# A change to a kernel

A Trainium2 kernel in Tile. Each change is traced through the code before it is run; then its result is given, and at the end why.

## The inputs

From the reference program:

~~~python
D_MODEL = 1024
BATCH = 1
SEQ = 1024
DEPTH = 1
N_HEADS_A = 4
HEAD_QK = 64
HEAD_V = 2 * HEAD_QK
ATTN_WIDTH = N_HEADS_A * HEAD_V
Q_BLOCK = 128
CONV_WIDTH = 512
CONV_KERNEL = 31
Q_COLS = N_HEADS_A * 2 * HEAD_QK
K_COLS = N_HEADS_A * 2 * HEAD_QK
V_COLS = ATTN_WIDTH
GLU_COLS = 2 * CONV_WIDTH
GATE_COLS = 2 * D_MODEL
IN_COLS = Q_COLS + K_COLS + V_COLS + GLU_COLS + GATE_COLS
D_FF = ((8 * D_MODEL + 3 * 256 - 1) // (3 * 256)) * 256
N_BUCKETS = 32
MAX_EXACT = 16
MAX_DISTANCE = 128
EPS = 1e-6
NEG_INF = -1e30
kernel_name = 'hybrid_diffattn_conformer_adaln_block'
_first_inputs = setup_inputs
_narrow_inputs = setup_inputs
~~~

The reference program's inputs, by name, type and shape:

~~~text
x: float32 [1, 1024, 1024]
c: float32 [1, 1024]
w_ada: float32 [1, 1024, 6144]
b_ada: float32 [1, 6144]
norm1_g: float32 [1, 1024]
norm2_g: float32 [1, 1024]
final_g: float32 [1024]
w_in: float32 [1, 1024, 4608]
lambda_q1: float32 [1, 64]
lambda_k1: float32 [1, 64]
lambda_q2: float32 [1, 64]
lambda_k2: float32 [1, 64]
rel_bias: float32 [32, 4]
attn_sub_g: float32 [1, 128]
w_o_attn: float32 [1, 512, 1024]
conv_w: float32 [1, 31, 512]
conv_b: float32 [1, 512]
conv_ln_g: float32 [1, 512]
conv_ln_b: float32 [1, 512]
w_o_conv: float32 [1, 512, 1024]
b_o_conv: float32 [1, 1024]
w_out: float32 [1, 1024, 1024]
w_ffn_in: float32 [1, 1024, 5632]
w_ffn_out: float32 [1, 2816, 1024]
~~~

## The kernel

This version passes the check below. Parts that the changes do not touch are left out, as marked.

~~~python
import math
from contextlib import ExitStack
from functools import partial
import concourse.bass as bass
import concourse.tile as tile
from concourse import mybir
from concourse.masks import make_identity
from concourse._compat import with_exitstack
F32 = mybir.dt.float32
F32R = mybir.dt.float32r
AF = mybir.ActivationFunctionType
ALU = mybir.AluOpType
AX = mybir.AxisListType
P = 128
S = 1024
D = 1024
KD = D // P
KH = KD // 2
# ... lines 19 to 23 left out
NFF = DFF // P
# ... lines 25 to 27 left out
HB = 512
# ... lines 29 to 63 left out
OCH = False
WA = (0, 0, 0, 0, 4, 4, 5, 5, 7)
AO = (0, 0, 1, 0, 0, 0, 2, 0)
AW = ((1, 0, 0, 1, 0, 7, 3, 0), (0, 0, 0, 0, 0, 0, 0, 0))
NWB = 10
# ... lines 69 to 72 left out
GP = 3
# ... lines 74 to 81 left out
O_CB = 72
O_LNG = 76
# ... lines 84 to 89 left out
def tile_hybrid_block(ctx: ExitStack, tc: tile.TileContext, xT, vecs, cvec, lamv, relb, bsel, bmask, jrev,
# ... lines 91 to 110 left out
    V, A, T, G = Engine(nc.vector), Engine(nc.scalar), Engine(nc.tensor), nc.gpsimd
# ... lines 112 to 115 left out
    wp = ctx.enter_context(tc.tile_pool(name="wp", bufs=2))
    tp = ctx.enter_context(tc.tile_pool(name="tp", bufs=4))
    sp = ctx.enter_context(tc.tile_pool(name="sp", bufs=NSLOT))
    dp = ctx.enter_context(tc.tile_pool(name="dp", bufs=1, space=bass.MemoryType.DRAM))
    def slot(name, dt=F32):
        return sp.tile([P, S], dt, tag="s4", name=name)
    def t2(name, dt=F32):
        return tp.tile([P, HB], dt, tag="t2", name=name)
# ... lines 124 to 128 left out
    def hf_sl(hf):
        return slice(hf * HB, (hf + 1) * HB)
    def split_hi(dst, src, scale=1.0):
        return A.activation(dst, src, AF.Copy, scale=scale)
    def split(hi, lo, src):
        split_hi(hi, src)
        V.tensor_tensor(out=lo, in0=src, in1=hi.bitcast(F32), op=ALU.subtract)
    def modulate(hi, lo, tmp, x, rstd, scale, shift):
        V.scalar_tensor_tensor(out=tmp, in0=x, scalar=scale, in1=rstd, op0=ALU.mult, op1=ALU.mult)
        A.activation(hi, tmp, AF.Identity, bias=shift)
        V.scalar_tensor_tensor(out=lo, in0=tmp, scalar=shift, in1=hi.bitcast(F32), op0=ALU.add, op1=ALU.subtract)
    class Weights:
        def __init__(self, src, n, name):
            self.src, self.n, self.name = src, n, name
        def load(self):
            self.raw = wp.tile([P, D], F32, tag="wraw", name=f"wr_{self.name}")
            if len(self.src.shape) == 3:
                k = self.src.shape[0]
                nc.sync.dma_start(self.raw[:, :self.n].rearrange("p (a n) -> p a n", a=k),
                                  self.src.rearrange("a p n -> p a n"))
            else:
                nc.sync.dma_start(self.raw[:, :self.n], self.src)
        def high(self):
            self.hi = wp.tile([P, D], F32R, tag="whi", name=f"wh_{self.name}")
            split_hi(self.hi[:, :self.n], self.raw[:, :self.n])
        def low(self):
            self.lo = wp.tile([P, D], F32R, tag="wlo", name=f"wl_{self.name}")
            V.tensor_tensor(out=self.lo[:, :self.n], in0=self.raw[:, :self.n], in1=self.hi.bitcast(F32)[:, :self.n],
                            op=ALU.subtract)
# ... lines 158 to 175 left out
    def sum_squares(st, m, src, n=KD, dve=False, one=False):
        sq = t2("sq")[:, 0:st.shape[-1]]
        if dve:
            last = V.tensor_tensor(out=sq, in0=src, in1=src, op=ALU.mult)
        else:
            last = A.activation(sq, src, AF.Square)
# ... lines 182 to 190 left out
    def rstd_from(pss, scale, after=None, new=None):
        if after is not None:
            table("natural_log", after)
        rs = []
        for ps in pss:
            r = (new or t2)("rstd")[:, 0:ps.shape[-1]]
            rs.append(r)
            lns = A.activation(r, ps, AF.Ln, bias=eps, scale=scale)
        with tc.issue_after(lns.ins):
            for r in rs:
                A.activation(r, r, AF.Exp, scale=-0.5)
        return rs
    def col(g, k):
        return cols[:, g * KD + k:g * KD + k + 1]
    def ada_sum(g, k, ch, run=lambda f, *a, **kw: f(*a, **kw)):
        i = g * KD + k
        run(V.tensor_tensor_reduce, out=ch, in0=ch, in1=crow, scale=1.0, scalar=bada[:, i:i + 1], op0=ALU.mult,
            op1=ALU.add, accum_out=col(g, k))
# ... lines 209 to 213 left out
    def ada_fetch(pool, tag, bufs=1):
# ... lines 215 to 218 left out
    def ada_step(pool, n=1, fixed=False):
        for _ in range(n):
            if ada_in:
                (g, k), ch, tag = ada_in.pop(0)
                if fixed:
                    with tc.issue_after(V.last.ins):
                        ada_sum(g, k, ch)
                else:
                    ada_sum(g, k, ch)
                if pool is not None:
                    ada_fetch(pool, *tag)
    def conv_steps(p, n):
        cv.append(u[p])
        cw = O_CW + p * CONV
        bias = vec[:, O_CB + p:O_CB + p + 1]
        def tap(s):
            return vec[:, cw + CONV - 1 - s:cw + CONV - s]
        for a in range(S - n, -1, -n):
            src = u[p]
# ... lines 238 to 270 left out
    bsum = small[:, 12:12 + KH]
# ... lines 272 to 279 left out
        V.tensor_scalar(out=bada[:, g * KD:(g + 1) * KD], in0=bada[:, g * KD:(g + 1) * KD], scalar1=1.0, scalar2=None,
                        op0=ALU.add)
# ... lines 282 to 293 left out
        return psG.tile([P, HB], F32, tag="G", name=name)
    with tc.tile_pool(name="psS", bufs=2, space=bass.MemoryType.PSUM) as psS, \
            tc.tile_pool(name="psT", bufs=2, space=bass.MemoryType.PSUM) as psT:
        def bankT(name):
            return psT.tile([P, HB], F32, tag="T", name=name)
        def rms_stat(get, dve=False):
# ... lines 300 to 336 left out
        with tc.tile_pool(name="st", bufs=2) as st:
# ... lines 338 to 362 left out
                    raw = wp.tile([P, D], F32, tag="wraw", name="wqk")
# ... lines 364 to 404 left out
            act(A.activation, r0, ps, AF.Ln, bias=eps, scale=1.0 / D)
            act(A.activation, r0, r0, AF.Exp, scale=-0.5)
# ... lines 407 to 410 left out
            hs = hf_sl(0)
            def xn(k):
                if k < KD:
                    vec_(V.tensor_tensor, out=xs[k], in0=xs[k], in1=r0, op=ALU.mult)
            def lo0(k):
                vec_(V.tensor_tensor, out=hlo[k][:, hs], in0=xs[k], in1=hhi[k].bitcast(F32)[:, hs], op=ALU.subtract)
# ... lines 417 to 421 left out
            for k in range(KD):
                act(A.activation, xs[k], xs[k], AF.Identity, bias=col(0, k), scale=col(1, k))
# ... lines 424 to 426 left out
                if k % 2 == 0 and k + 2 < KD:
                    wvr.append(wv_load(k + 2))
# ... lines 429 to 445 left out
                vt = [(slice(t * P, (t + 1) * P), vps[t // 2][:, hf_sl(t % 2)]) for t in range(4)]
# ... lines 447 to 453 left out
                for i in range(QS[k - 1] if k else 0, QS[k]):
                    ks = slice(i * P, (i + 1) * P)
                    for j, w in enumerate(wqk):
                        mm3(gps[j], w[0][:, ks], w[1][:, ks], hhi[i][:, 0:HB], hlo[i][:, 0:HB], i == 0, i == KD - 1)
                for i in range(len(xs1), X1[k]):
                    xs1.append(xtile(i, 1))
            vf.extend(slot(f"vf{h}") for h in range(H))
            for t in range(4):
                evac_v(vps[t // 2][:, hf_sl(t % 2)], t)
# ... lines 463 to 468 left out
            for k in range(KD):
                ks = slice(k * P, (k + 1) * P)
                for j, w in enumerate(wqk):
                    mm3(gps[j], w[0][:, ks], w[1][:, ks], hhi[k][:, HB:S], hlo[k][:, HB:S], k == 0, k == KD - 1)
                for t in range(4, 8):
                    tcs = slice(t * P, (t + 1) * P)
                    mm3(vps[t // 2 - 2][:, hf_sl(t % 2)], hhi[k][:, tcs], hlo[k][:, tcs], wvh[k], wvl[k],
# ... lines 476 to 478 left out
            for t in range(4, 8):
                evac_v(vps[t // 2 - 2][:, hf_sl(t % 2)], t)
# ... lines 481 to 486 left out
        for j in range(2):
            V.tensor_tensor(out=lt[:, 2 * j, :], in0=lt[:, 2 * j, :], in1=lt[:, 2 * j + 1, :], op=ALU.mult)
            V.tensor_reduce(out=le[:, j:j + 1], in_=lt[:, 2 * j, :], axis=AX.X, op=ALU.add)
        A.activation(le, le, AF.Exp)
        V.tensor_tensor(out=nlam, in0=le[:, 0:1], in1=le[:, 1:2], op=ALU.subtract)
        V.tensor_scalar(out=nlam, in0=nlam, scalar1=LAM_INIT, scalar2=-1.0, op0=ALU.add, op1=ALU.mult)
        V.tensor_scalar(out=g08, in0=vec[:, O_SUBG:O_SUBG + 1], scalar1=(1.0 - LAM_INIT) * 2.0 ** -32, scalar2=None,
                        op0=ALU.mult)
# ... lines 495 to 502 left out
        V.tensor_tensor(out=bm[:H, 0:384], in0=bps[:H, 0:384], in1=bm[:H, 0:384], op=ALU.add)
# ... lines 504 to 516 left out
        class Proj:
            def __init__(self, col, begin, evac):
                self.begin, self.evac = begin, evac
                self.w = Weights(w_in[col], D, f"in{col}")
            def step(self, s):
# ... lines 522 to 527 left out
                mm3(self.ps, self.w.hi[:, ks], self.w.lo[:, ks], hhi[k][:, hf_sl(hf)], hlo[k][:, hf_sl(hf)],
# ... lines 529 to 531 left out
        def copy_half(ps, t, hf):
            A.activation(t[:, hf_sl(hf)], ps, AF.Copy)
# ... lines 534 to 540 left out
        def k_proj(h):
            def begin():
                qks[h].extend(k_tiles(h))
                return qks[h]
            return Proj(H + h, begin, evac_k)
        def lin_proj(p):
            def begin():
                u.append(slot(f"u{p}"))
# ... lines 549 to 555 left out
        def ga_proj(m):
            def begin():
                y.append(slot(f"y{m}"))
# ... lines 559 to 561 left out
        for h in range(H):
            work.extend([lin_proj(h), gate_proj(h)])
            work.extend([q_proj(h + 1), k_proj(h + 1)] if h < H - 1 else [ga_proj(m) for m in range(NGA)])
        pos = [0, 0]
        def project(n):
            for _ in range(n):
# ... lines 568 to 570 left out
                if i + 1 < len(work):
                    nxt = work[i + 1].w
                    if s_ == WL[0]:
                        nxt.load()
                    if s_ == WL[1]:
                        nxt.high()
                    if s_ == WL[2]:
                        nxt.low()
                work[i].step(s_)
                pos[:] = (i, s_ + 1) if s_ < 2 * KD - 1 else (i + 1, 0)
        class Softmax:
            def __init__(self, h, i, qk):
                self.h, self.i, self.qk, self.n = h, i, qk, (i + 1) * P
                st = tp.tile([P, 16], F32, tag="mn", name="mn", bufs=4)
                self.mn, self.ls = st[:, 0:4], st[:, 4:6]
# ... lines 586 to 588 left out
            def scores(self, j, ps):
                q, kd, kl = self.qk[0][j], self.qk[1][j], self.qk[2][j]
                qs = slice(self.i * P, (self.i + 1) * P)
                for c0 in range(0, self.n, HB):
                    cs = slice(c0, min(self.n, c0 + HB))
                    T.matmul(ps[:, cs], q[:, qs], kd[:, cs], start=True, stop=False)
                    T.matmul(ps[:, cs], q[:, qs], kl[:, cs], start=False, stop=True)
            def softmax(self, j, ps, e):
                mn, n, w0 = self.mn, self.n, self.w0
                init = mn[:, 2 + j:3 + j] if self.i >= 2 else 3.0e38
                V.tensor_tensor_reduce(out=ps[:, w0:n], in0=ps[:, w0:n], in1=self.bw, scale=1.0, scalar=init,
                                       op0=ALU.add, op1=ALU.min, accum_out=mn[:, j:j + 1])
                A.activation(e[:, :n], ps[:, :n], AF.Exp, bias=mn[:, j:j + 1], scale=-1.0,
                             accum_out=self.ls[:, j:j + 1])
            def run(self, j):
                mn, w0 = self.mn, self.w0
                if self.n > HB:
# ... lines 606 to 610 left out
                    self.es.append(e)
                elif j == 0:
                    pt = psS.tile([P, S], F32, tag="S", name="sc")
                    et = wt.tile([P, S], F32, tag="e", name="e", bufs=4)
                    pss = [pt[:, hf_sl(j)] for j in range(2)]
                    self.es = [et[:, hf_sl(j)] for j in range(2)]
# ... lines 617 to 623 left out
        def weights(es, ls, n):
            V.reciprocal(ls, ls)
            if n >= E2A:
                V.tensor_tensor(out=ls[:, 1:2], in0=ls[:, 1:2], in1=nlam, op=ALU.mult)
                A.activation(es[1][:, :n], es[1][:, :n], AF.Copy, scale=ls[:, 1:2])
            else:
                V.tensor_scalar(out=es[1][:, :n], in0=es[1][:, :n], scalar1=ls[:, 1:2], scalar2=nlam, op0=ALU.mult,
                                op1=ALU.mult)
            V.scalar_tensor_tensor(out=es[0][:, :n], in0=es[0][:, :n], scalar=ls[:, 0:1], in1=es[1][:, :n],
                                   op0=ALU.mult, op1=ALU.add)
            return es[0]
        def turn(jp, t, ws):
            last = t == jp
            wps = bankT("wps")
            for kb in (2 * t, 2 * t + 1):
                for qi in range(2):
# ... lines 640 to 642 left out
                    if last and kb == 2 * jp + 1:
                        c0 = 2 * P
                    T.transpose(wps[:, c0:c0 + P], ws[qi][:, kb * P:(kb + 1) * P], ident)
            n = 3 * P if last else 4 * P
            th, tl = (wt.tile([P, n], F32R, tag=f"wt{n}", name=nm, bufs=2 if last else 6) for nm in ("wth", "wtl"))
# ... lines 648 to 662 left out
        class Norm:
            sc = 2.0 ** (10 - 7 - 64)
            def __init__(self, h, hf):
                self.af = aT[h][:, hf_sl(hf)]
            def square(self):
                self.sq = t2("asq")
                A.activation(self.sq, self.af, AF.Square, scale=2.0 ** -5)
            def rsqrt(self):
# ... lines 671 to 673 left out
                A.activation(self.r, self.ps, AF.Ln, bias=eps64, scale=self.sc)
                A.activation(self.r, self.r, AF.Exp, scale=-0.5)
                self.last = A.activation(self.sq, self.r, AF.Square)
            def newton(self):
                V.scalar_tensor_tensor(out=self.sq, in0=self.ps, scalar=heps, in1=self.sq, op0=ALU.add, op1=ALU.mult)
                A.activation(self.sq, self.sq, AF.Copy, bias=1.5, scale=-0.5 * self.sc)
            def scale(self):
                V.tensor_tensor(out=self.r, in0=self.r, in1=self.sq, op=ALU.mult)
                V.scalar_tensor_tensor(out=self.r, in0=self.ps, scalar=SQ_MAX, in1=self.r, op0=ALU.is_lt, op1=ALU.mult)
                V.scalar_tensor_tensor(out=self.af, in0=self.af, scalar=g08, in1=self.r, op0=ALU.mult, op1=ALU.mult)
        conv_pool.append(wt)
# ... lines 685 to 687 left out
        for h in range(H):
            aT.append(slot(f"a{h}"))
            vh = slot(f"vh{h}", F32R)
            vl = slot(f"vl{h}", F32R)
# ... lines 692 to 702 left out
            def C_(n):
                if n and convs:
                    ntaps[0] += n
                    with tc.issue_after(V.last.ins):
# ... lines 707 to 714 left out
            def T_(jp, *ts):
                for t in ts:
                    tw.setdefault(jp, []).append(turn(jp, t, (wf[2 * jp], wf[2 * jp + 1])))
            def V_(jp):
                av_pair(h, jp, tw[jp], vh, vl)
            def W_(hf):
                split(vh[:, hf_sl(hf)], vl[:, hf_sl(hf)], vf[h][:, hf_sl(hf)])
            def Y_(hf, stage):
                if stage == 0:
                    nm[hf] = Norm(h, hf)
                (nm[hf].square, nm[hf].rsqrt, nm[hf].newton, nm[hf].scale)[stage]()
            def G_(stage):
                if stage == 0:
                    assert pos[0] > 4 * h + 1
                    with tc.issue_after(nm[0].last.ins):
# ... lines 730 to 732 left out
                else:
# ... lines 734 to 736 left out
                    G_.last = V.tensor_tensor(out=u[h], in0=u[h], in1=gts[h], op=ALU.mult)
                    if h < NCA:
                        convs.append(conv_steps(h, HB))
            steps = dict(F=F_, C=C_, S=S_, N=N_, T=T_, V=V_, W=W_, Y=Y_, G=G_)
            for x in PLAN[h].split():
                steps[x[0]](*[int(a) for a in x[1:].split(",")])
            gated = G_.last
# ... lines 744 to 746 left out
    with tc.tile_pool(name="ps2", bufs=6, space=bass.MemoryType.PSUM) as ps2, ExitStack() as fxs:
# ... lines 748 to 751 left out
        def bank(name):
            return ps2.tile([P, HB], F32, tag="B", name=name)
        conv_pool[0] = sx
        convs.extend(conv_steps(p, S) for p in range(NCA, NCV))
        class ConvNorm:
            def means(self):
# ... lines 758 to 760 left out
                for p in range(1, NCV):
                    V.tensor_tensor(out=acc, in0=cv[0] if p == 1 else acc, in1=cv[p], op=ALU.add)
                self.acc = acc
            def center(self):
                for hf in range(2):
                    ps = bankG("mu")
                    T.matmul(ps, ones, self.acc[:, hf_sl(hf)], start=True, stop=True)
                    mu = t2("mu")
                    A.activation(mu, ps, AF.Copy, scale=1.0 / (NCV * P))
                    for p in range(NCV):
                        cf = cv[p][:, hf_sl(hf)]
                        V.tensor_tensor(out=cf, in0=cf, in1=mu, op=ALU.subtract)
            def squares(self):
                self.sqs = []
                for hf in range(2):
                    for p in range(NCV):
                        sq = t2("csq")
                        self.last = A.activation(sq, cv[p][:, hf_sl(hf)], AF.Square)
                        if p:
                            V.tensor_tensor(out=self.sqs[hf], in0=self.sqs[hf], in1=sq, op=ALU.add)
                        else:
                            self.sqs.append(sq)
            def scales(self):
# ... lines 784 to 786 left out
                self.rs = rstd_from(pvs, 1.0 / (NCV * P), self.last)
            def finish(self):
                for p in range(NCV):
                    for hf in range(2):
                        cf = cv[p][:, hf_sl(hf)]
                        V.tensor_tensor(out=cf, in0=cf, in1=self.rs[hf], op=ALU.mult)
                for p in range(NCV):
                    ch, cl = slot(f"cvh{p}", F32R), slot(f"cvl{p}", F32R)
                    cacts.append((ch, cl))
                    A.activation(cv[p], cv[p], AF.Silu, bias=vec[:, O_LNB + p:O_LNB + p + 1],
                                 scale=vec[:, O_LNG + p:O_LNG + p + 1])
# ... lines 798 to 804 left out
        def ga(m, w, low):
            y.append(xslot(f"y{m}"))
            for hf in range(2):
                ps = (bankG if m == NGA else bank)("ga")
                gemm_half(ps, w, hacts, hf)
                A.activation(y[m][:, hf_sl(hf)], ps, AF.Sigmoid)
                advance(convs, CG[hf])
                if hf == 0:
                    low()
                    if m == NGA:
                        split_a(range(AS, H))
        def oa(m0, w, low):
            for i, m in enumerate((m0, m0 + 1)):
                for hf in range(2):
                    ps = bank("oa")
                    gemm_half(ps, [t[:, i * HB:(i + 1) * HB] for t in w], aacts, hf)
                    V.tensor_tensor(out=y[m][:, hf_sl(hf)], in0=ps, in1=y[m][:, hf_sl(hf)], op=ALU.mult)
                    advance(convs, CO[i])
                    if i == 0 and hf == 1:
                        low()
        def gc(m, w, low):
            sgcs.append(slot(f"sgc{m}"))
            for hf in range(2):
                f = stages.get((m, hf))
                if f == cn.finish:
                    low()
                    low = lambda: None
# ... lines 832 to 835 left out
                A.activation(sgcs[m][:, hf_sl(hf)], ps, AF.Sigmoid)
                advance(convs, CG[hf])
                if hf == 0:
                    low()
                ada_step(sx, AG[2 * m + hf], True)
        jobs = [(ga, m, Weights(w_in[GA + m], D, f"ga{m}")) for m in range(NGA, KD)]
        for m in range(0, KD, 2):
            i = [j[1] for j in jobs].index(m + 1) + 1
            jobs.insert(i + OAD if m + 2 < KD else len(jobs), (oa, m, Weights(w_oa[m:m + 2], D, f"oa{m}")))
        jobs.extend((gc, m, Weights(w_in[GA + KD + m], D, f"gc{m}")) for m in range(KD))
# ... lines 846 to 848 left out
        jobs[1][2].load()
        jobs[1][2].high()
        aacts = []
        def split_a(hs):
            for h in hs:
                aacts.append((slot(f"ah{h}", F32R), slot(f"al{h}", F32R)))
                split(*aacts[h], aT[h])
        split_a(range(AS))
        def run(jobs):
            for i, (job, m, w) in enumerate(jobs):
                nxt = jobs[i + 1] if i + 1 < len(jobs) else None
                if nxt and i:
                    nxt[2].load()
                    nxt[2].high()
                low = nxt[2].low if nxt else lambda: None
                if job == oc and m == 0:
                    in_order(OCH, (T, V))
                job(m, (w.hi, w.lo), low)
        yacts = []
        x1 = []
        h2acts = []
        def oc(m0, w, low):
            for i, m in enumerate((m0, m0 + 1)):
                yh = slot(f"yh{m}", F32R)
                yl = slot(f"yl{m}", F32R)
                yacts.append((yh, yl))
                for hf in range(2):
                    hs = hf_sl(hf)
                    sg = sgcs[m][:, hs]
                    ps = bank("oc")
                    gemm_half(ps, [t[:, i * HB:(i + 1) * HB] for t in w], cacts, hf)
                    V.scalar_tensor_tensor(out=sg, in0=ps, scalar=vec[:, O_BOC + m:O_BOC + m + 1],
                                           in1=sg, op0=ALU.add, op1=ALU.mult)
                    V.tensor_tensor(out=sg, in0=y[m][:, hs], in1=sg, op=ALU.add)
                    split(yh[:, hs], yl[:, hs], sg)
                    if i == 0 and hf == 1:
                        low()
                ada_step(sx, AO[m], OCH)
        class Norm2:
            def __init__(self, hf):
                self.hs = hf_sl(hf)
                self.one = hf == 0
            def add(self, m):
                self.sq = t2("sq")
                last = A.activation(self.sq, x1[m][:, self.hs], AF.Square)
                if m == 0:
                    self.acc = self.sq
                elif m < KD - 1 or self.one:
                    V.tensor_tensor(out=self.acc, in0=self.acc, in1=self.sq, op=ALU.add)
                if m == KD - 3:
                    self.last = last
            def stat(self):
                st = bankG("st2")
                T.matmul(st, ones, self.acc, start=True, stop=self.one)
                if not self.one:
                    T.matmul(st, ones, self.sq, start=False, stop=True)
                self.r = rstd_from([st], 1.0 / D, self.last)[0]
            def scale(self, m):
                x = x1[m][:, self.hs]
                V.scalar_tensor_tensor(out=x, in0=x, scalar=col(4, m), in1=self.r, op0=ALU.mult, op1=ALU.mult)
            def shift(self, m):
                x = x1[m][:, self.hs]
                A.activation(x, x, AF.Identity, bias=col(3, m))
            def apply(self, m):
                self.scale(m)
                self.shift(m)
        norms = [Norm2(hf) for hf in range(2)]
        x1_d = dp.tile([KD, P, S], F32, name="x1_d")
        g_d = dp.tile([NFF, P, S], F32, name="g_d")
        gs_d = dp.tile([NST * 7, P, S], F32R, name="gs_d")
        acts = {}
        fx, ada_last = [], []
        def fslot(name, dt=F32):
            return fx[0].tile([P, S], dt, tag="raw", name=name, bufs=2)
        def act_block(name, j, src):
            t = slot(f"{name}_{j}", F32R)
            acts.setdefault(name, []).append(t)
            split(t[:, :HB], t[:, HB:], src)
        def apply0(m):
            norms[0].apply(m)
            act_block("A11" if m < KH else "A12", m % KH, x1[m][:, :HB])
        def wo(i, w, low):
            hf, m = divmod(i, KD)
            hs = hf_sl(hf)
            if i == 0:
                ada_step(None, len(ada_in), OCH)
                sxs.close()
                fx.append(fxs.enter_context(tc.tile_pool(name="fx", bufs=1)))
                for _ in range(2):
                    ada_fetch(fx[0], "raw", 2)
            if hf == 0:
# ... lines 940 to 945 stand in the diff
                norms[0].stat()
            V.scalar_tensor_tensor(out=x1[m][:, hs], in0=ps, scalar=col(2, m), in1=x1[m][:, hs],
# ... lines 948 to 957 stand in the diff
                for n in range(LEAD):
                    prepare(n)
        class Pair:
            PRODUCTS = (("A11", "B11", "X"), ("S1", "T1", "Z"), ("S2", "T2", "X"), ("S4", "B22", "Z"),
                        ("S3", "T3", "X"), ("A12", "B21", "Y"), ("A22", "T4", "X"))
            n = HB
            def __init__(self, i):
                self.i = i
                self.up = i % 2 == 1
                self.f = i // 2 * 2
                self.w, self.banks, self.kept = {}, {}, {}
            def shape(self, ap):
                return ap
            def raw(self, odd):
                if odd:
                    return fx[0].tile([P, D], F32, tag="raw", name="rawu", bufs=2)
                return wp.tile([P, D], F32, tag="wraw", name="rawg")
            def load(self):
                raw = []
                for n in range(2):
                    raw.append(self.raw(self.up))
                    nc.sync.dma_start(raw[n], w_fi[self.f + n + (NFF if self.up else 0)])
                (b11, b21), (b12, b22) = ((t[:, :HB], t[:, HB:]) for t in raw)
                self.b = dict(B11=b11, B21=b21, B12=b12, B22=b22)
            def source(self, name):
                b, n = self.b, self.n
                if name == "T1":
                    self.t = fx[0].tile([P, S], F32, tag="tt", name="tt", bufs=2)
                if name[0] == "T":
                    b[name] = self.shape(self.t[:, n:2 * n] if name == "T3" else self.t[:, :n])
                    x, y = dict(T1=("B12", "B11"), T2=("B22", "T1"), T3=("B22", "B12"), T4=("B21", "T2"))[name]
                    V.tensor_tensor(out=b[name], in0=b[x], in1=b[y], op=ALU.subtract)
                return b[name]
            def prepare(self, p):
                self.low(self.high(p))
            def high(self, p):
                name = self.PRODUCTS[p][1]
                src = self.b[name] if name in self.b else self.source(name)
# ... lines 996 to 1004 stand in the diff
                return acts[name]
            def product(self, p, part=None):
                an, bn, x = self.PRODUCTS[p]
                part = part or range(self.n // P)
                if part[0] == 0:
                    self.first = x not in self.banks
                first = self.first
                if first and part[0] == 0:
                    self.banks[x] = bank("f" + x.lower())
                w = self.w[bn]
                for k in part:
                    a = self.blocks(an)[k]
                    ks = slice(k * P, (k + 1) * P)
                    ls = slice(self.n + k * P, self.n + (k + 1) * P)
                    mm3(self.banks[x], w[:, ks], w[:, ls], a[:, :HB], a[:, HB:], first and k == 0,
                        k == self.n // P - 1, skip_group_check=not first)
            def keep(self, name, x):
                self.kept[name] = t2("kept" + name)
                A.activation(self.kept[name], self.banks[x], AF.Copy)
            def out(self, hf, n, x, kept=None):
                sg = hidden[self.f + n] = hidden.get(self.f + n) or slot(f"g{self.f + n}")
                sg, ps = sg[:, hf_sl(hf)], self.banks[x]
                if not self.up:
                    if kept:
                        V.tensor_tensor(out=sg, in0=ps, in1=self.kept[kept], op=ALU.add)
                    A.activation(sg, sg if kept else ps, AF.Silu)
                    return
                if kept:
                    t = self.kept[kept]
                    V.tensor_tensor(out=t, in0=ps, in1=t, op=ALU.add)
                    ps = t
                V.tensor_tensor(out=sg, in0=ps, in1=sg, op=ALU.mult)
            def evacuate(self, p):
                if p == 0:
                    self.keep("a", "X")
                elif p == 1:
                    self.keep("c", "Z")
                elif p == 2:
                    self.keep("b", "X")
                elif p == 3:
                    self.out(0, 1, "Z", "b")
                elif p == 4:
                    self.out(1, 1, "X", "c")
                    self.store(1)
                elif p == 5:
                    self.out(0, 0, "Y", "a")
                else:
                    self.out(1, 0, "X")
                    self.store(0)
            def store(self, n):
                f = self.f + n
                if self.up and f // 2 not in STR and f < NFF - 2:
                    G.dma_start(g_d[f], hidden[f])
        class Group(Pair):
            n = GP * P
# ... lines 1060 to 1065 left out
            def load(self):
                b = []
                for n in range(2):
                    raw = self.raw(self.up)
                    c0 = 2 * P * STR[0] + self.g * 2 * self.n
                    nc.sync.dma_start(raw[:, :2 * self.n], w_fo[self.m + n][:, c0:c0 + 2 * self.n])
                    t = raw[:, :2 * self.n].rearrange("p (a h n) -> p h a n", h=2, n=P)
                    b.append((t[:, 0], t[:, 1]))
                (b11, b21), (b12, b22) = b
                self.b = dict(B11=b11, B21=b21, B12=b12, B22=b22)
            def blocks(self, name):
                return gacts[self.g][name]
            def evacuate(self, p):
                hf, n, x = self.OUT[p]
                t = x1[self.m + n][:, hf_sl(hf)]
                V.scalar_tensor_tensor(out=t, in0=self.banks[x], scalar=col(5, self.m + n), in1=t, op0=ALU.mult,
                                       op1=ALU.add)
        def g_steps(i):
            a11, a21 = (hidden[2 * i][:, hf_sl(hf)] for hf in range(2))
            a12, a22 = (hidden[2 * i + 1][:, hf_sl(hf)] for hf in range(2))
            def step(name, src, x=None, y=None, op=ALU.subtract):
                def f():
                    t = src
                    if x is not None:
                        t = src if src is not None else t2("gs1")
                        V.tensor_tensor(out=t, in0=x, in1=y, op=op)
                    if name in ("A11", "S1", "S4"):
                        b = slot("gst", F32R)
                    else:
                        b = fx[0].tile([P, D], F32R, tag="wb", name="gstw", bufs=NWB - 4)
                    split_hi(b[:, :HB], t)
                    def rest():
                        V.tensor_tensor(out=b[:, HB:], in0=t, in1=b[:, :HB].bitcast(F32), op=ALU.subtract)
                        G.dma_start(gs_d[(i - STR[0]) * 7 + GB.index(name)], b)
                    return rest
                return f
            return [step("A12", a12), step("A22", a22), step("A11", a11), step("S1", None, a21, a22, ALU.add),
                    step("S3", a21, a11, a21), step("S2", a11, a22, a21), step("S4", a12, a12, a11)]
        hidden = {}
        pairs = [Pair(i) for i in range(NFF)]
        order = [(pairs[j], p) for p in (0, 5, 1, 2, 3, 4, 6) for j in range(2)]
        order += [(g, p) for g in pairs[2:] for p in range(7)]
        nblock, nfx = [0], [NWB - 4]
        def weight_block():
            n = nblock[0] % (nfx[0] + 4)
            nblock[0] += 1
            if n < nfx[0]:
                return fx[0].tile([P, D], F32R, tag="wb", name="wb", bufs=NWB - 4)
            return wp.tile([P, D], F32R, tag="whi" if n % 2 else "wlo", name="wbp")
# ... lines 1115 to 1124 stand in the diff
                    if 0 <= i - k < KH:
# ... lines 1126 to 1144 stand in the diff
            split_hi(t[:, :HB], src)
# ... lines 1146 to 1163 stand in the diff
        in_order(True, (T, V, A))
        for m in range(WA[KD], KD):
            apply0(m)
        two = pairs[:2]
        V.tensor_tensor(out=bsum, in0=cols[:, 3 * KD:3 * KD + KH], in1=cols[:, 3 * KD + KH:4 * KD], op=ALU.add)
        def products(p):
            for k in range(KH):
                for g in two:
                    g.product(p, (k,))
        def evacuations(p):
# ... lines 1174 to 1210 stand in the diff
        evacuations(6)
        prepare(16)
        nprep = 17
        gacts = {}
        x1 = []
        ORDER = [a for a, b, x in Pair.PRODUCTS]
        wanted = [(g, name, k) for g in range(NST // GP) for name in ORDER for k in range(GP)]
        def fetch_blocks(group, n):
            while n and wanted and wanted[0][0] == group:
                n -= 1
                g, name, k = wanted.pop(0)
                if GP * ORDER.index(name) + k in ((2, 3), (3, 4), (5, 6))[g]:
                    t = fx[0].tile([P, D], F32R, tag="wb", name="gbw", bufs=NWB - 4)
                else:
                    t = slot("gb", F32R)
                nc.gpsimd.dma_start(t, gs_d[(g * GP + k) * 7 + GB.index(name)])
                gacts.setdefault(g, {}).setdefault(name, []).append(t)
        def x1r():
            x1.append(slot(f"x1r{len(x1)}"))
            with tc.issue_after(T.last.ins):
                nc.sync.dma_start(x1[-1], x1_d[len(x1) - 1])
        seq = pairs + [Group(i) for i in range(NST // GP * KD // 2)]
        order += [(g, p) for g in seq[NFF:] for p in range(7)]
        late = []
        for n, (g, p) in enumerate(order):
            if n < 14:
                continue
            i = n // 7
            first = i < NFF
            if p == (1 if first else 3) and i + 2 < len(seq):
                seq[i + 2].load()
            g.product(p)
            if first and g.up and p == 4 and g.i // 2 in STR:
                late = g_steps(g.i // 2)
            lows = []
            for _ in range(2):
                if nprep < len(order) and nprep <= n + (LEAD if n < 16 else LEAD - 1 if nprep < 7 * NFF else LEAD2):
                    nfx[0] = NWB - 6 if nprep < 7 * NFF else 2
                    h = order[nprep][0]
                    lows.append(partial(h.low, h.high(order[nprep][1])))
                    nprep += 1
            if late:
                lows.append(late.pop(0)())
            g.evacuate(p)
            for f in lows:
                f()
            if first:
                if not g.up and p == 5 and ada_todo and g.i >= 4:
                    (c, k), ch = ada_todo.pop(0), slot("ada2")
                    nc.sync.dma_start(ch, w_ada[c, k])
                    ada_last.append((c, k, ch))
                if g.up and p == 2 and ada_last:
                    ada_sum(*ada_last.pop(0))
# ... lines 1264 to 1272 stand in the diff
                if i == NFF + 1 and p < 2:
                    with tc.issue_after(T.last.ins):
                        G.dma_start(g_d[NFF - 2 + p], hidden[NFF - 2 + p])
                if g.m == 2 and p == 0:
                    fetch_blocks(g.g + 1, 7)
                elif g.m == KD - 2:
                    fetch_blocks(g.g + 1, GP)
        in_order(False, (T, V, A))
        def fetch(f):
            raw = slot(f"gl{f}", F32R)
            nc.sync.dma_start(raw.bitcast(F32), g_d[f])
            return raw
        def g_split(f, raw):
            hi = slot(f"gh{f}", F32R)
            split(hi, raw, raw.bitcast(F32))
            return hi, raw
        grp = [f for f in range(NFF) if f // 2 not in STR]
        n = len(grp)
        raws = [fetch(f) for f in grp]
        g_acts = [g_split(f, raw) for f, raw in zip(grp, raws)]
        wl = []
        for q in range(0, KD, S // (n * P)):
            nm = S // (n * P)
            lo = slot("fol", F32R)
            hi = slot("foh", F32R)
            raw = wp.tile([P, D], F32, tag="wraw", name="for")
            for i in range(0, n, 2):
# ... lines 1300 to 1302 left out
            for i in range(nm):
                wl.append((hi[:, i * n * P:(i + 1) * n * P], lo[:, i * n * P:(i + 1) * n * P]))
        parts = (slice(0, HB), slice(HB, HB + HB // 2), slice(HB + HB // 2, S))
# ... lines 1306 to 1310 left out
        def end(hs, engine):
            sums = rest if hs == parts[-1] else [accs[hs]]
            for i, t in enumerate(sums):
                T.matmul(stf[hs], ones, t, start=(i == 0 and not rest), stop=(i == len(sums) - 1))
            r = rstd_from([stf[hs]], 1.0 / D, lasts[hs], fslot if hs != parts[-1] else None)[0]
            for m in range(KD):
                t = x1[m][:, hs]
                if weighted(hs, m):
                    engine.tensor_tensor(out=t, in0=t, in1=r, op=ALU.mult)
                else:
                    V.scalar_tensor_tensor(out=t, in0=t, scalar=fg(m), in1=r, op0=ALU.mult, op1=ALU.mult)
                (nc.scalar if m % 2 and hs == parts[-1] else nc.sync).dma_start(outT[m][:, hs], t)
        for i, hs in enumerate(parts):
            nt = hs.stop - hs.start
            stf[hs] = bankG("stf")[:, 0:nt]
            one = hs != parts[-1]
            for m in range(KD):
                ps = bank("fo")[:, 0:nt]
                for k, (ah, al) in enumerate(g_acts):
                    ks = slice(k * P, (k + 1) * P)
                    mm3(ps, wl[m][0][:, ks], wl[m][1][:, ks], ah[:, hs], al[:, hs], k == 0, k == n - 1)
                    if not one and m == KD - 1 and k == 1:
                        T.matmul(stf[hs], ones, accs[hs], start=True, stop=False)
                if i and m == EP:
                    end(parts[i - 1], G)
                t = x1[m][:, hs]
                V.scalar_tensor_tensor(out=t, in0=ps, scalar=col(5, m), in1=t, op0=ALU.mult, op1=ALU.add)
                final = KD - 1 if one else KD - NL - 1
                sq = t2("sq")[:, 0:nt] if m else bank("acc")[:, 0:nt]
                if one or m < KD - 1:
                    sqi = A.activation(sq, t, AF.Square)
                else:
                    V.tensor_tensor(out=sq, in0=t, in1=t, op=ALU.mult)
                if m == 0:
                    accs[hs] = sq
                elif one or m < KD - NL:
                    acc = sq if m == final else accs[hs]
                    V.tensor_tensor(out=acc, in0=accs[hs], in1=sq, op=ALU.add)
                    accs[hs] = acc
                else:
                    rest.append(sq)
                if m == (KD - 3 if one else KD - 2):
                    lasts[hs] = sqi
                if weighted(hs, m):
                    A.activation(t, t, AF.Copy, scale=fg(m))
# ... lines 1356 to 1371 left out
def kernel(x, c, w_ada, b_ada, norm1_g, norm2_g, final_g, w_in, lambda_q1, lambda_k1, lambda_q2, lambda_k2,
# ... lines 1373 to 1393 left out
    wada = np.ascontiguousarray(np.transpose(w_ada[0])).reshape(6, KD, P, D)
    wv = np.ascontiguousarray(w_in[0][:, 1024:1536]).reshape(KD, P, HB)
# ... lines 1396 to 1404 left out
    for n, a in named:
        arrays[f"in_{n}"] = a
        args.append(nc.dram_tensor(f"in_{n}", a.shape, mybir.dt.from_np(a.dtype), kind="ExternalInput").ap())
# ... lines 1408 to 1412 left out
    return np.ascontiguousarray(np.transpose(oT.reshape(D, S))).reshape(1, S, D)
~~~

## The check

Each version is built for the chip and then run in the instruction-level simulator with its race detector on. The run must end, and the outputs must be finite and agree with the reference within bounds. A version can fail by a data race, a semaphore race, a deadlock, NaN or inf, wrong values, a read of memory that it has not written, or a refusal by the build. The simulator fills memory that was never written with NaN and refuses most reads of bytes that still belong to an earlier tile. Tile gives a tile its slot at its first write; tiles of one tag take their slots in the order in which the code first writes them, while other ready work may be reordered; a deadlock over slots is found when the kernel is built.

## Change 1, to the kernel above

~~~diff
--- before.py
+++ after.py
@@ -940,6 +940,8 @@
                 x1.append(slot(f"x1_{m}"))
                 nc.sync.dma_start(x1[m], xT[m])
             low()
+            if i:
+                ada_step(fx[0], AW[(i - 1) // KD][(i - 1) % KD], OCH)
             ps = bank("wo")
             gemm_half(ps, w, yacts, hf)
             if i == KD + WS:
@@ -948,10 +950,12 @@
                                    op0=ALU.mult, op1=ALU.add)
             G.dma_start(x1_d[m][:, hs], x1[m][:, hs])
             norms[hf].add(m)
-            ada_step(fx[0], AW[hf][m], OCH)
             if hf:
                 for j in range(WA[m], WA[m + 1]):
                     apply0(j)
+            if i == 2 * KD - 1:
+                for j in range(KH - 1):
+                    weigh22(j)
             if i == 2 * KD - 2:
                 pairs[0].load()
                 pairs[1].load()
@@ -996,9 +1000,13 @@
                 w = self.w[name] = weight_block()
                 split_hi(self.shape(w[:, :self.n]), src)
                 return w, src
-            def low(self, part):
+            def low(self, part, dma=False):
                 w, src = part
                 n = self.n
+                if dma:
+                    A.activation(w[:, n:2 * n], w[:, :n].bitcast(F32), AF.Copy, scale=-1.0)
+                    G.dma_start(w[:, n:2 * n], src, accum_op=ALU.add)
+                    return
                 V.tensor_tensor(out=self.shape(w[:, n:2 * n]), in0=src, in1=self.shape(w[:, :n].bitcast(F32)),
                                 op=ALU.subtract)
             def blocks(self, name):
@@ -1115,10 +1123,10 @@
         def prepare(n):
             if n < len(order):
                 order[n][0].prepare(order[n][1])
-        def both(*ns):
+        def both(*ns, dma=False):
             parts = [(order[n][0], order[n][0].high(order[n][1])) for n in ns]
             for g, part in parts:
-                g.low(part)
+                g.low(part, dma)
         def staged(*stages):
             for i in range(KH + len(stages) - 1):
                 for k, f in enumerate(stages):
@@ -1126,19 +1134,47 @@
                         f(i - k)
         def new_block(name):
             acts[name] = [None] * KH
-        sums1 = {}
+        wide, sums1, a22s = [], [], []
+        def weigh22(j):
+            if not wide:
+                wide.extend(slot(f"su{i}") for i in range(KH))
+                for i in range(KH):
+                    sums1.append(wide[i // 2][:, hf_sl(i % 2)])
+                    a22s.append(wide[KH // 2 + i // 2][:, hf_sl(i % 2)])
+            A.activation(a22s[j], x1[KH + j][:, HB:], AF.Copy, scale=col(4, KH + j))
+        def weigh1(j):
+            V.scalar_tensor_tensor(out=sums1[j], in0=x1[j][:, HB:], scalar=col(4, j), in1=a22s[j], op0=ALU.mult,
+                                   op1=ALU.add)
         def scale1(j):
-            for m in (j, KH + j):
-                norms[1].scale(m)
+            if j == KH - 1:
+                weigh1(j)
+            t = sums1[j]
+            V.tensor_tensor(out=t, in0=t, in1=norms[1].r, op=ALU.mult)
             acts["S1"][j] = slot(f"S1_{j}", F32R)
-            t = sums1[j] = two[j % 2].t[:, HB:]
-            V.tensor_tensor(out=t, in0=x1[j][:, HB:], in1=x1[KH + j][:, HB:], op=ALU.add)
             A.activation(acts["S1"][j][:, :HB], t, AF.Identity, bias=bsum[:, j:j + 1])
-            for m in (j, KH + j):
-                norms[1].shift(m)
         def low1(j):
             t = acts["S1"][j]
             V.scalar_tensor_tensor(out=t[:, HB:], in0=sums1[j], scalar=bsum[:, j:j + 1],
+                                   in1=t[:, :HB].bitcast(F32), op0=ALU.add, op1=ALU.subtract)
+        def sum2(j):
+            t = sums1[j]
+            V.scalar_tensor_tensor(out=t, in0=t, scalar=bsum[:, j:j + 1], in1=x1[j][:, :HB], op0=ALU.add,
+                                   op1=ALU.subtract)
+            high("S2", j, t)
+        def sum3(j):
+            norms[1].scale(j)
+            a21 = x1[j][:, HB:]
+            V.scalar_tensor_tensor(out=a21, in0=x1[j][:, :HB], scalar=col(3, j), in1=a21, op0=ALU.subtract,
+                                   op1=ALU.subtract)
+            high("S3", j, a21)
+        def sum22(j):
+            t = a22s[j]
+            V.tensor_tensor(out=t, in0=t, in1=norms[1].r, op=ALU.mult)
+            acts["A22"][j] = slot(f"A22_{j}", F32R)
+            A.activation(acts["A22"][j][:, :HB], t, AF.Identity, bias=col(3, KH + j))
+        def low22(j):
+            t = acts["A22"][j]
+            V.scalar_tensor_tensor(out=t[:, HB:], in0=a22s[j], scalar=col(3, KH + j),
                                    in1=t[:, :HB].bitcast(F32), op0=ALU.add, op1=ALU.subtract)
         def high(name, j, src):
             t = acts[name][j] = slot(f"{name}_{j}", F32R)
@@ -1146,18 +1182,10 @@
         def low(name, j, src):
             t = acts[name][j]
             V.tensor_tensor(out=t[:, HB:], in0=src, in1=t[:, :HB].bitcast(F32), op=ALU.subtract)
-        def sums(j):
-            a11, a21, a22 = x1[j][:, :HB], x1[j][:, HB:], x1[KH + j][:, HB:]
-            V.tensor_tensor(out=a21, in0=a11, in1=a21, op=ALU.subtract)
-            V.tensor_tensor(out=a11, in0=a22, in1=a21, op=ALU.subtract)
-            high("S2", j, a11)
         def sum4(j):
             a12 = x1[KH + j][:, :HB]
-            V.tensor_tensor(out=a12, in0=a12, in1=x1[j][:, :HB], op=ALU.subtract)
+            V.tensor_tensor(out=a12, in0=a12, in1=sums1[j], op=ALU.subtract)
             high("S4", j, a12)
-        def blocks(name, get):
-            new_block(name)
-            staged(lambda j: high(name, j, get(j)), lambda j: low(name, j, get(j)))
         jobs += [(oc, m, Weights(w_oc[m:m + 2], D, f"oc{m}")) for m in range(0, KD, 2)]
         jobs.extend((wo, i, Weights(w_out[i % KD], D, f"wo{i}")) for i in range(2 * KD))
         run(jobs)
@@ -1174,37 +1202,43 @@
             for g in two:
                 g.evacuate(p)
         both(6, 7, 8, 9)
+        for j in range(KH - 1):
+            weigh1(j)
+        for t in ("T3", "T4"):
+            for g in two:
+                g.source(t)
+        pairs[2].load()
+        pairs[3].load()
         two[0].product(0)
         norms[1].stat()
+        weigh22(KH - 1)
         two[1].product(0)
-        evacuations(0)
+        both(10, 11, dma=True)
         new_block("S1")
         for g in two:
             g.product(5)
         staged(scale1, low1)
+        evacuations(0)
         products(1)
         new_block("S2")
-        staged(sums, lambda j: low("S2", j, x1[j][:, :HB]))
+        staged(sum2, lambda j: low("S2", j, sums1[j]))
         evacuations(5)
         evacuations(1)
         products(2)
         new_block("S4")
         staged(sum4, lambda j: low("S4", j, x1[KH + j][:, :HB]))
+        both(12, 13, dma=True)
         evacuations(2)
         products(3)
-        for t in ("T3", "T4"):
-            for g in two:
-                g.source(t)
-        pairs[2].load()
-        pairs[3].load()
-        both(10, 11)
-        blocks("S3", lambda j: x1[j][:, HB:])
+        new_block("S3")
+        staged(sum3, lambda j: low("S3", j, x1[j][:, HB:]))
         evacuations(3)
         for g in two:
             g.product(4)
-        both(12, 13)
-        blocks("A22", lambda j: x1[KH + j][:, HB:])
-        evacuations(4)
+        two[0].evacuate(4)
+        new_block("A22")
+        staged(sum22, low22)
+        two[1].evacuate(4)
         for g in two:
             g.product(6)
         both(14, 15)
@@ -1264,9 +1298,10 @@
                 if i == NFF - 2 and p == 5:
                     fetch_blocks(0, 4)
                 if i == NFF - 1:
+                    if p == 0:
+                        x1r()
+                        x1r()
                     fetch_blocks(0, GP)
-                    if p >= 5:
-                        x1r()
             else:
                 if p in (3, 5) and len(x1) < KD:
                     x1r()
~~~

### Trace

1. The hunks, in the diff's order.
   - `wo`: `ada_step` moves from the end of trip i-1 to after `low()` of trip i (tag "raw" in `fx`). At i = 15 `weigh22(0..2)` is added (tag "s4").
   - `low`/`both`: a `dma` flag writes -hi with ScalarE, then a GpSimd accumulating DMA into `w[:, n:2 * n]`.
   - Helpers: `weigh22`, `weigh1`, `scale1`, `sum2`, `sum3`, `sum22` and `low22` replace `sums` and `blocks`, with four new "s4" tiles `su0..su3`.
   - Main sequence: T3/T4 sources and loads of pairs 2 and 3 move earlier, `evacuations(0)` moves after `staged(scale1, low1)`, and S3 and A22 are built through `norms[1].r`.
   - Last hunk: two `x1r()` calls move to p == 0 (tag "s4").

2. `ada_step`. Trip i uses `AW[(i - 1) // KD][(i - 1) % KD]`: i = 1 takes AW[0][0] = 1, i = 6 takes 7, i = 7 takes 3, i = 15 takes AW[1][6] = 0. Only AW[1][7] = 0 is dropped. Every fetch comes before `pairs[1].load()` at i = 14, which uses the same "raw" tag. The column sums keep their count and order, so no entry is lost.

3. `weigh22` at i = 15. It reads `x1[4..6][:, HB:]`, written by the `V.scalar_tensor_tensor` of trips 12 to 14, and `col(4, 4..6)`. `a22s[0]` and `a22s[1]` are the halves of `su2`; `a22s[2]` is the first half of `su3`. `weigh22(3)` runs later and writes the second half of `su3`, ahead of `weigh1(3)` inside `scale1(3)`. `weigh1(0..2)` write `sums1` before `scale1` reads them. Is anything read unwritten? No: each half has its writer earlier under the same name. NSLOT is left out, so an "s4" total cannot be formed. The first `su` write follows the last wo gemm in the code, and that gemm is the last reader of `yacts`.

4. T3, T4 and raws. `order[10], order[11]` are p = 4 (T3) and 12, 13 are p = 6 (T4). `source("T3")` writes `t[:, HB:]`, no longer borrowed by `sums1`. `source("T4")` overwrites T2 in `t[:, :HB]`, after `both(6, 7, 8, 9)` has read T2 for its high and low. `pairs[2].load()` takes the "wraw" tiles after the last reads of B12, B21 and B22, which are these sources and the earlier preparations. Closed by that order.

5. The accumulating DMA. Is it legal? The Trainium skill's DMA page ties accumulate and cast to GpSimd, and `G` is `nc.gpsimd`. It also warns that nothing holds the bytes between the accumulate's read and write. Here the other accesses are the ScalarE write before and the matmul reads after, on the same tile, which dependency tracking orders. The value is src - hi.

6. Arithmetic. S1 = (x1[j]·col4 + x1[4+j]·col4)·r + bsum; S2 = S1 - A11; S3 = (A11 - col3) - scaled A21; S4 = A12 - S2; A22 = scaled + col3. These agree with the removed forms. `x1[j][:, :HB]` still holds A11 at `sum2` and `sum3`, since the old overwrite is gone.

7. PSUM banks. Two pairs with X, Y and Z make six, and `bufs=6`. `evacuations(0)` copies X before `products(2)` accumulates into it. Moving it only lengthens the hold on X. Closed.

8. Tag "t2". `t2` is `tp.tile([P, HB], dt, tag="t2", name=name)` in a pool of `bufs=4`. `norms[1].r` comes from `rstd_from([st], 1.0 / D, self.last)[0]`, with `new` None, so it is a "t2" tile. Formerly r was read last in `scale1`, which scaled all eight tiles. Now `sum3` calls `norms[1].scale(j)` and `sum22` has `in1=norms[1].r`. How many "t2" tiles live together?
   - After `norms[1].stat()`: r, 1.
   - `evacuations(0)`: kept a for two pairs, 3.
   - `evacuations(5)`: `out(0, 0, "Y", "a")` reads both kept a for the last time, 1.
   - `evacuations(1)`: kept c twice, 3.
   - `evacuations(2)`: kept b of `two[0]`, 4; kept b of `two[1]`, a fifth.

9. Can one of the four be released before that fifth write? Kept c is read by p = 4 (`self.out(1, 1, "X", "c")`), and r by `sum3` and `sum22`; both lie further on. Kept b of `two[0]` is read at `evacuations(3)`, also further on. Could the scheduler run `two[0].evacuate(3)` early? `in_order(True, (T, V, A))` stands before this sequence; its body is left out, but its name and arguments put T, V and A in code order. On V, `evacuations(3)` comes after `staged(sum3, ...)`, whose `low("S3", 0)` reads `t[:, :HB]` written by `high("S3", 0)` on A. That activation follows `keep("b", "X")` of `two[1]` on A, the instruction waiting for a slot.

10. The cycle: keep b of `two[1]` (A) waits for a "t2" slot; the slot nearest to release needs evacuate(3) on V; that stands behind `low("S3", 0)`; that needs `high("S3", 0)` on A, behind the keep. The old code had c and b only, exactly four, with r gone, so it just fitted. Nothing on the new path drops r: `sum22(3)` is its last reader, four stages later.

11. The remaining place: `x1r()` twice at p == 0 of trip i = NFF - 1 instead of at p = 5 and 6. The count of x1r tiles is unchanged, and they precede `fetch_blocks` in "s4" order. Room there rests on the unseen NSLOT, so no fault is claimed.

12. Weighing. The values, the reads, the banks and the new DMA hold up on the printed lines. The certain fault is five live tiles over four "t2" slots with in-order T, V and A. It does not depend on timing, and it is met while the build allocates slots, before any number is computed. The forecast is a deadlock found at the build. What remains uncertain is the unseen body of `in_order`.

Verdict before the run: it deadlocks (chance of passing: 9 in 100).

### Result

The version deadlocked.

~~~text
DeadlockException: Deadlock detected!
Tile rawg_5953 (needed by I-5954, InstDMACopy from kernel.py::983) is waiting for a slot of tag 'wraw' of pool 'wp' (bufs=2); all of that tag's slots are held by rawg_5598, rawg_5600.
Tile rawu_6088 (needed by I-6089, InstDMACopy from kernel.py::983) is waiting for a slot of tag 'raw' of pool 'fx' (bufs=2); all of that tag's slots are held by rawu_5602, rawu_5604.
Tile keptb_5796 (needed by I-5797, InstActivation from kernel.py::101) is waiting for a slot of tag 't2' of pool 'tp' (bufs=4); all of that tag's slots are held by keptb_5794, keptc_5742, keptc_5744, rstd_5623.
If the tiles on a line above must be live at the same time, raise bufs= for their tag or give some of them another tag.
  line 1444, in kernel: with tile.TileContext(nc) as tc:
~~~

## Trying a fix

Steps 8 to 10 found this fault: `keptb_5796` is the fifth "t2" tile, and the holders are `keptb_5794`, `keptc_5742`, `keptc_5744` and `rstd_5623`. The repair tried keeps r outside "t2"; its own statistics bank `st` serves without new SBUF.

~~~diff
--- before.py
+++ after.py
@@ -903,5 +903,5 @@
                 if not self.one:
                     T.matmul(st, ones, self.sq, start=False, stop=True)
-                self.r = rstd_from([st], 1.0 / D, self.last)[0]
+                self.r = rstd_from([st], 1.0 / D, self.last, None if self.one else lambda name: st)[0]
             def scale(self, m):
                 x = x1[m][:, self.hs]
~~~

The two kept c and two kept b tiles now fill exactly four "t2" slots. `Ln` and `Exp` run in place in the fp32 bank, and each VectorE reader of r has its other tensor in SBUF. The bank is held until `sum22(3)`; the next printed `bankG` call is `stf`. Likely no left-out line needs it sooner. The unseen NSLOT could still hide an "s4" deadlock, and the accumulating DMA has not yet been run. Chance of passing: 77 in 100.

The patched version passed the check.

The check passes, so in the simulator the "t2" deadlock is gone, nothing later in "s4" blocks, and the accumulating DMA and the values stand; the patched version was not run on a chip. This cures the fault and keeps the whole change. It gives up one "G" bank until `sum22(3)`; the forecast guessed that left-out lines need none sooner.

## Why change 1 failed

Tag "t2" of pool `tp` has `bufs=4`, and a tile keeps its slot until its last reader is done; both come from the code and Tile's slot rule. Before the change, the `norms[1].scale(m)` calls in `scale1` were the last readers of r, so r had left "t2" before the two kept c and two kept b filled it.

On a chip. The build stops while the instructions are being ordered, so no program exists and nothing reaches a chip.

The trace in hindsight. The forecast of a deadlock was right, by the right cause. Steps 8 to 10 decided it: their count is the message's list of holders. Step 10's ordering still rests on the unseen body of `in_order`; the message confirms the holders, and the pass with r outside "t2" fits.

Step 11 is false in "they precede `fetch_blocks` in "s4" order": `fetch_blocks(0, 4)` at `i == NFF - 2 and p == 5` comes before both `x1r()` calls; only later `fetch_blocks` calls follow them. Step 7 is false in "Moving it only lengthens the hold on X": `self.banks` keeps the X bank for p = 2, 4 and 6, so the bank is held up to `evacuate(6)` in both versions, and the move only delays a read of it. Neither touches the finding.

The failed build said nothing of the values in step 6, the accumulating DMA in step 5 or the "s4" room left open in steps 3 and 11. The patched version keeps all of them and passed the check.

To carry over. When a change gives a pooled tile later readers, recount all live tiles of that tag at each allocation up to the new last reader, and check whether the release that would free a slot stands behind the waiting instruction on in-order engines.
